# A change to a kernel

A Trainium2 kernel in raw Bass. Each change is traced through the code before it is run; then its result is given, and at the end why.

## The inputs

From the reference program:

~~~python
D_MODEL = 1024
BATCH = 1
SEQ = 512
DEPTH = 2
DEC_BATCH = 8
DEC_SEQ = 1
PAST_LEN = 2048
PAGE_SIZE = 128
N_A_LAYERS = DEPTH // 2
N_B_LAYERS = DEPTH - N_A_LAYERS
SSM_GROUP = 16
SSM_GROUPS = D_MODEL // SSM_GROUP
SSM_STATE = 64
DT_MIN = 0.001
DT_MAX = 0.1
N_HEADS = 16
QK_NOPE = 64
QK_ROPE = 32
V_HEAD = 64
Q_LORA = 512
KV_LORA = 256
ROPE_THETA = 10000.0
Q_BLOCK = 128
SM_SCALE = 1.0 / math.sqrt(QK_NOPE + QK_ROPE)
NEG_INF = -1e30
PEER_HEADS = 8
N_KEYS = 128
N_EXPERTS = N_KEYS * N_KEYS
PEER_D_KEY = 256
PEER_TOPK = 16
PEER_TOKEN_BLOCK = 128
EPS = 1e-6
kernel_name = "yoco_s5_mla_peer_adaln_step"
~~~

The reference program's inputs, by name, type and shape:

~~~text
x_prompt: float32 [1, 512, 1024]
x_sample: float32 [8, 1, 1024]
state_ssm_re: float32 [1, 8, 64, 64]
state_ssm_im: float32 [1, 8, 64, 64]
cache_kv_latent: float32 [160, 128, 256]
cache_k_rope: float32 [160, 128, 32]
page_table: int32 [8, 16]
c_prompt: float32 [1, 1024]
c_sample: float32 [8, 1024]
w_mod: float32 [2, 1024, 6144]
b_mod: float32 [2, 6144]
g_norm: float32 [2, 2, 1024]
ssm_a_re: float32 [1, 64, 64]
ssm_a_im: float32 [1, 64, 64]
ssm_log_dt: float32 [1, 64]
ssm_b_re: float32 [1, 64, 64, 16]
ssm_b_im: float32 [1, 64, 64, 16]
ssm_c_re: float32 [1, 64, 16, 64]
ssm_c_im: float32 [1, 64, 16, 64]
ssm_d: float32 [1, 1024]
ssm_w_glu: float32 [1, 1024, 2048]
w_mod_kv: float32 [1024, 2048]
b_mod_kv: float32 [2048]
g_kv_norm: float32 [1024]
w_dkv: float32 [1024, 256]
g_ckv: float32 [256]
w_kr: float32 [1024, 32]
w_ukv: float32 [256, 16, 128]
w_dq: float32 [1, 1024, 512]
g_cq: float32 [1, 512]
w_uq: float32 [1, 512, 1536]
w_o: float32 [1, 1024, 1024]
peer_w_q: float32 [2, 1024, 2048]
peer_keys: float32 [2, 8, 2, 128, 128]
peer_u: float32 [2, 16384, 1024]
peer_v: float32 [2, 16384, 1024]
w_mod_final: float32 [1024, 2048]
b_mod_final: float32 [2048]
g_final: float32 [1024]
~~~

## The kernel

This version passes the check below. Parts that the changes do not touch are left out, as marked.

~~~python
from contextlib import ExitStack
import numpy as np
import concourse.bass as bass
from concourse import mybir
F32 = mybir.dt.float32
I32 = mybir.dt.int32
U32 = mybir.dt.uint32
ALU = mybir.AluOpType
ACT = mybir.ActivationFunctionType
AX = mybir.AxisListType
P = 128
D = 1024
KD = D // P
SEQ = 512
NTILE = SEQ // P
NB = 8
NC9 = 1 + NB
# ... lines 18 to 25 left out
PH = 8
# ... lines 27 to 30 left out
RING = 6
SGRP = 8
NH = 16
NOPE = 64
ROPE = 32
# ... lines 36 to 38 left out
KVL = 256
PAST = 2048
SM_SCALE = QKD ** -0.5
NR = G // RG
MB = 512
NMB = 32
# ... lines 45 to 51 stand in the diff
        sem_names = {}
        def sem(name):
            sem_names[name] = ctx.enter_context(nc.semaphore(name))
# ... lines 55 to 58 left out
        def at(off, n, p0=0, p1=P):
            assert off + n <= ARENA, (off, n)
            return arena[p0:p1, off:off + n]
        def scratch(name, shape):
            return nc.dram_tensor(name, shape, F32, kind="Internal").ap()
        mod_dram = scratch("mod_rows", (NC9, NMB * MB))
# ... lines 65 to 75 left out
        SILU = o; o += KD * NC9
        ONES = o; o += 16
        STAT = o; o += 64
        MODB = o; o += 2 * MB
        LAMT = o; o += 8 * (G // 2)
        ST0 = o; o += 2 * (G // 2) * NB
        MODO = MODB
        R32 = 32
# ... lines 84 to 86 left out
        TOEP = o; o += G * P
# ... lines 88 to 95 left out
        assert o <= ARENA, o
# ... lines 97 to 101 left out
        assert NPAB <= 2304 and 2304 + 2 * D <= G * UC
# ... lines 103 to 105 left out
        assert CBT + TC * G <= PARC
# ... lines 107 to 112 left out
        MOD_PLACES = [[(TOEP, TOEP + HALF_MOD), (TOEP + 2 * HALF_MOD, TOEP + 3 * HALF_MOD)],
                      [(BLX, BLX + HALF_MOD), (BLX + 2 * HALF_MOD, HX)]]
        ident = at(IDENT, P)
        MQ4 = MB // 4
        def mod_bank(b, q, one=False):
            return psum[R32 * q:R32 * q + NC9, 7 if one else 6 + b, 0:MQ4]
        silu = at(SILU, KD * NC9).rearrange("p (k r) -> p k r", k=KD)
        ones = at(ONES, 16)
# ... lines 121 to 151 left out
        HALF = G // 2
# ... lines 153 to 159 left out
        s_modw = [sem(f"mod_weights_loaded{i}") for i in range(2)]
        s_modmm = [sem(f"mod_products_done{i}") for i in range(2)]
        s_modev = [sem(f"mod_rows_copied{i}") for i in range(2)]
# ... lines 163 to 165 left out
        s_modst = [sem(f"mod_rows_stored{i}") for i in range(2)]
# ... lines 167 to 205 left out
        def norm_no(stage, j):
            return NORMS.index((stage, j)) + 1
# ... lines 208 to 213 left out
        def row_no(passes, stage, j):
            slot = row_slot(stage, j)
            mine = [(q, m) for q in passes[:passes.index(stage) + 1] for m in range(5 if q != stage else j + 1)
                    if row_slot(q, m) == slot and not (passes is LOADS and (q, m) in NOT_LOADED)]
            return 16 * sum(4 if row == ("residual", 4) else 1 for row in mine)
        ROUNDS = ([("m", 0), ("m", 1), ("s", 0)] + [("u", r) for r in range(NR)]
                  + [("i", 0), ("k", 0), ("m", 2), ("i", 1), ("k", 1), ("m", 3), ("i", 2), ("k", 2), ("i", 3), ("k", 3)]
                  + [("t", r) for r in range(NR)] + [("y", r) for r in range(NR)])
# ... lines 222 to 229 stand in the diff
            mine = [key for key in ROUNDS if WHO[key[0]] == who]
            for n, key in enumerate(mine):
                copied[key] = (who, n + 1)
# ... lines 233 to 235 left out
        def half_of(key):
            kind, r = key
            return r % 2 if kind == "y" else int(kind in "is")
# ... lines 239 to 243 left out
        def mods_between(key):
            return [divmod(MOD_FIRST + n, 2) for n, after in enumerate(MOD_AFTER) if after == key]
        def pairs(eng, first, last, pair):
            if first == 0:
                for b in range(2):
                    pair(0, b, True)
            with eng.Fori(first // 2 + (first == 0), last // 2) as i:
# ... lines 251 to 256 left out
        assert 4 * HALF * NSEG + HALF * NB <= ARENA - MS - D and 2 * SEG * HALF <= D
# ... lines 258 to 382 left out
        def peer_plan(layer):
# ... lines 384 to 417 left out
            first = [[] for _ in range(64)]
# ... lines 419 to 508 left out
        SUB = o; o += 1 + NB
# ... lines 510 to 526 left out
        MX = o; o += 2 * D
        MH = o; o += 2 * D
        MHT = o; o += 2 * D
# ... lines 530 to 535 left out
        FX, FSC, FSH = MX + D, MH, MHT
# ... lines 537 to 541 left out
        CK0 = o; o += KVL * 16
        ROWK = KVL * 16
        ROWR = ROPE * 16
        CK = [CK0, QTM, QTM + ROWK + ROWR]
# ... lines 546 to 566 left out
        CKR = [MHT + D, CK[1] + ROWK, CK[2] + ROWK]
# ... lines 568 to 626 left out
        s_kvs = [sem(f"latents_stored{i}") for i in range(2)]
# ... lines 628 to 638 left out
        s_ktr = sem("rotary_keys_spread")
        s_vp = sem("value_products")
        s_vc = sem("values_copied")
        s_fl = sem("first_rows_and_mods_loaded")
# ... lines 643 to 654 left out
        s_x3 = sem("attention_out_ready")
        s_pix = sem("page_rows_ready")
        s_ck = [sem(f"cache_rows_landed{i}") for i in range(3)]
# ... lines 658 to 681 left out
        def _(sp):
            sp.dma_start(at(SILU, KD * NC9), a["c_t"]).then_inc(s_in, 16)
# ... lines 684 to 689 left out
            sp.dma_start(at(GBC, D), a["g_norm"][0:1, :].partition_broadcast(P)).then_inc(s_mods5, 16)
            sp.dma_start(at(XS, D, 0, NB), a["x_sample"]).then_inc(s_x5, 16)
            def mod_loads(first, last, places):
                def pair(i, b, fresh=False):
                    w = a["w_mod"][bass.ds(2 * i + b, 1), :, :].rearrange("o p n -> (o p) n")
                    for k in range(2):
                        if not fresh:
                            sp.wait_ge(s_modmm[b], 2 * i - 1 + k)
                        sp.dma_start(at(places[b][k], HALF_MOD), w[:, k * HALF_MOD:(k + 1) * HALF_MOD]
                                     ).then_inc(s_modw[b], 16)
                    sp.dma_start(at(MODB + b * MB, MB, 0, 1), a["b_mod"][bass.ds(2 * i + b, 1), :]
                                 ).then_inc(s_modw[b], 16)
                pairs(sp, first, last, pair)
            mod_loads(0, MOD_S5 + 2, MOD_PLACES[0])
            for b in range(2):
                sp.wait_ge(s_modst[b], 16 * (MOD_S5 // 2))
            sp.dma_start(mod_s, mod_dram[0:1, 0:D].partition_broadcast(P)).then_inc(s_mods5, 16)
            sp.dma_start(mod_a, mod_dram[0:1, D:2 * D].partition_broadcast(P)).then_inc(s_mods5, 16)
            sp.dma_start(at(SHS, D, 0, NB), mod_dram[1:NC9, 0:D]).then_inc(s_mods5, 16)
            sp.dma_start(at(SCS, D, 0, NB), mod_dram[1:NC9, D:2 * D]).then_inc(s_mods5, 16)
            mod_loads(MOD_S5 + 2, MOD_ONE, MOD_PLACES[0])
# ... lines 711 to 728 stand in the diff
            sp.wait_ge(s_wglu, 16)
            sp.wait_ge(s_mm, len(ROUNDS))
            for q in (1, 2):
# ... lines 732 to 734 left out
            sp.dma_start(at(PMOD, 2 * D), mod_dram[0:1, 3 * D:5 * D].partition_broadcast(P)).then_inc(s_pmod, 16)
            sp.dma_start(at(PTMP, D), a["g_norm"][1:2, :].partition_broadcast(P)).then_inc(s_pmod, 16)
# ... lines 737 to 752 left out
            def glu_beside_experts():
# ... lines 754 to 762 left out
                sp.dma_start(at(PMOD + 2 * D, D), mod_dram[0:1, 5 * D:6 * D].partition_broadcast(P)
                             ).then_inc(s_pmod, 16)
                sp.dma_start(at(PMOD + 3 * D, 3 * D, 0, NB), mod_dram[1:NC9, 3 * D:6 * D]).then_inc(s_pmod, 16)
# ... lines 766 to 772 stand in the diff
                sp.dma_start(at(HSP, D), a["g_norm"][2 * layer + 1:2 * layer + 2, :].partition_broadcast(P)
                             ).then_inc(s_pmod, 16)
            def final_loads():
                sp.dma_start(at(FMOD, 2 * D), mod_dram[0:1, 14 * D:16 * D].partition_broadcast(P)
                             ).then_inc(s_mm1, 16)
                sp.dma_start(at(FG, D), a["g_final"].partition_broadcast(P)).then_inc(s_mm1, 16)
            def peer_weights(layer, m):
                n_ = KD * HQ // 4
                sp.dma_start(at(WQ + m * n_, n_), a["peer_wq"][layer][:, m * n_:(m + 1) * n_]
                             ).then_inc(s_pw if layer == 0 or m == 1 else s_lw if m else s_fl, 16)
            def peer_keys(layer):
                sp.dma_start(at(KEYS, 2 * PH * P), a["peer_keys"][layer]).then_inc(s_k1, 16)
            def peer_tiles(layer, x_in, xs_in, x_out, xs_out):
# ... lines 786 to 805 left out
                for b in range(5):
                    t = t0 + b
                    if b == 3 and layer:
                        sp.wait_ge(s_ph, t + 1)
                        sp.dma_start(at(FMODS, 2 * D, 0, NB), mod_dram[1:NC9, 14 * D:16 * D]).then_inc(s_mm1, 16)
                    if b == 3:
# ... lines 812 to 815 left out
                        for q in range(NB):
                            sp.dma_start(at(HSP, D, 16 * q, 16 * q + 16),
                                         ph_dram[q:q + 1, :].partition_broadcast(16)).then_inc(s_shb, 16)
# ... lines 819 to 839 left out
                    store(t)
                if layer:
                    for j in (3, 4):
# ... lines 843 to 849 stand in the diff
            def gains(rows):
                for m, src in enumerate((a["g_kv_norm"], a["g_norm"][2:3, :])):
                    sp.dma_start(at(AMHT[m] if rows == P else SGAIN + m * D, D, 0, rows),
                                 src.partition_broadcast(rows)).then_inc(s_mm1, 16)
# ... lines 854 to 856 left out
            def latent_store(j):
# ... lines 858 to 861 left out
                sp.dma_start(kd, kvr[:, 0:KVL]).then_inc(s_kvs[j % 2], 16)
                sp.dma_start(rd, kvr[:, KVL:KVC]).then_inc(s_kvs[j % 2], 16)
# ... lines 864 to 866 left out
            def attention_weights():
# ... lines 868 to 876 left out
                sp.dma_start(at(GCKV, KVL), a["g_ckv"].partition_broadcast(P)).then_inc(s_mw, 16)
                sp.dma_start(at(GCQ, QL), a["g_cq"].partition_broadcast(P)).then_inc(s_mw, 16)
# ... lines 879 to 897 left out
            def attention_sync():
# ... lines 899 to 907 left out
                for dst, src, rows in ((WK, "w_k", P), (WV, "w_v", P), (WKT, "w_kt", NOPE)):
                    n_ = a[src].shape[1]
                    sp.dma_start(at(dst, n_, 0, rows), a[src]).then_inc(s_lw, 16)
# ... lines 911 to 914 left out
                sp.dma_start(at(MH, D), mod_dram[0:1, 8 * D:9 * D].partition_broadcast(P)).then_inc(s_mw, 16)
                for g in range(4):
                    sp.dma_start(at(MH + D, 256, 32 * g, 32 * g + NB),
                                 mod_dram[1:NC9, 8 * D + 256 * g:8 * D + 256 * (g + 1)]).then_inc(s_mw, 16)
                for j in range(5):
# ... lines 920 to 925 left out
                    else:
                        for g in range(4):
                            sp.dma_start(at(X4, 256, 32 * g, 32 * g + NB), x2s_dram[:, 256 * g:256 * (g + 1)]
# ... lines 929 to 940 stand in the diff
                sp.wait_ge(s_cs, NB)
                peer_weights(1, 1)
# ... lines 943 to 946 left out
                peer_weights(1, 3)
                attention_store(4)
# ... lines 949 to 954 stand in the diff
                    sp.dma_start(x3_dram[P * j:P * (j + 1)], at(MX + (j % 2) * D, D)).then_inc(s_rst[j % 2], 16)
                    return
# ... lines 957 to 964 left out
        def _(pool):
            pool.memset(ones, 1.0).then_inc(s_const, 1)
            pool.wait_ge(s_h5, 2)
            pool.memset(u2[:, :, CH:UC], 0.0).then_inc(s_tz, 1)
            pool.dma_start(mod_a, a["ssm_d"].partition_broadcast(P)).then_inc(s_dld, 16)
            wait_copied(pool, ("s", 0))
            pool.memset(u2[96:P - GP, :, CH + NB:UC], 0.0).then_inc(s_tz, 1)
            for b in range(2):
                pool.wait_ge(s_modmm[b], MOD_ONE)
            for c in range(1, 4):
                pool.memset(toep[32 * c:32 * c + 32, :, 0:32 * c], 0.0).then_inc(s_tz, 1)
            def gather(t, m, ix):
# ... lines 977 to 982 left out
                pool.indirect_dma_start(ring[r], None, a[f"peer_uv{t // 5}"],
                                        bass.IndirectOffsetOnAxis(ap=ix, axis=0)).then_inc(landed[r], 16)
            def peer_gathers(layer):
# ... lines 986 to 990 left out
                        gather(t, m, idx[:, m:m + 1])
                ixs = at(IXS, SGRP).bitcast(I32)
# ... lines 993 to 1000 stand in the diff
            def attention_pool():
                pool.wait_ge(s_tqh, 5)
                pool.wait_ge(s_tlc, 10)
                pool.tensor_copy(kt_[NOPE:QKD], at(KRT, SEQ, NOPE, QKD).unsqueeze(1).to_broadcast([ROPE, NH, SEQ])
                                 ).then_inc(s_ktr, 1)
                rows = at(SUB + 1, NB).bitcast(I32)
# ... lines 1007 to 1015 stand in the diff
                    if b >= 3:
                        pool.wait_ge(s_cpv, b - 2)
                    ck = CK[b % 3]
                    pool.indirect_dma_start(at(ck, ROWK), None, a["cache_kv"],
                                            bass.IndirectOffsetOnAxis(ap=rows[:, b:b + 1], axis=0)
                                            ).then_inc(s_ck[b % 3], 16)
                    pool.indirect_dma_start(at(CKR[b % 3], ROWR), None, a["cache_kr"],
                                            bass.IndirectOffsetOnAxis(ap=rows[:, b:b + 1], axis=0)
                                            ).then_inc(s_ck[b % 3], 16)
# ... lines 1025 to 1030 left out
        def _(act):
# ... lines 1032 to 1037 left out
            act.activation(at(SILT, KD * NC9), at(SILU, KD * NC9), ACT.Exp, scale=-1.0).then_inc(s_silu, 1)
# ... lines 1039 to 1052 left out
            def mod_copy(i, b, fresh=False, one=False):
                if not fresh:
                    act.wait_ge(s_modst[b], 16 * i)
                act.wait_ge(s_modmm[b], 2 * i + 2)
                for q in range(4):
                    ins = act.activation(at(MODO + b * MB + MQ4 * q, MQ4, R32, R32 + NC9), mod_bank(b, q, one),
                                         ACT.Copy)
                    ins.then_inc(s_modev[b], 1)
                act.wait_ge(s_modev[b], 4 * i + 4)
                act.dma_start(mod_dram[:, bass.ds((2 * i + b) * MB, MB)],
                              at(MODO + b * MB, MB, R32, R32 + NC9)).then_inc(s_modst[b], 16)
            def mod_evac(first, last):
                pairs(act, first, last, mod_copy)
            mod_evac(0, MOD_S5)
# ... lines 1067 to 1070 left out
            for gp in range(2):
                rows = slice(64 * gp, 64 * gp + 64)
                for m, t in enumerate((TC, 1)):
                    for k, (src, sign) in enumerate(((pw_re, 1.0), (pw_re, 1.0), (pw_im, -1.0), (pw_im, 1.0))):
                        c0 = (4 * m + k) * HALF
                        act.activation(lamt[rows, c0:c0 + HALF], src[rows, t, gp:G:2], ACT.Copy, scale=sign
# ... lines 1077 to 1079 left out
            mod_evac(MOD_S5, MOD_FIRST)
            for key in ROUNDS[:round_no[("y", 0)]]:
                kind, r = key
                if WHO[kind] == "V":
                    for pair in mods_between(key):
# ... lines 1085 to 1091 stand in the diff
                ps = half(key)
                if kind == "u":
                    for s in range(2):
# ... lines 1095 to 1100 left out
                elif kind == "t":
                    out = toep.rearrange("p (r g) m -> p r g m", r=NR)
                    src = ps.rearrange("p r (g m) -> p r g m", g=4)
                    for c in range(4):
                        rows, t0 = slice(32 * c, 32 * c + 32), 32 * c
                        ins = act.activation(out[rows, :, 4 * r:4 * r + 4, t0:P], src[rows, :, :, t0:P], ACT.Copy)
                        if c < 3:
                            link(ins)
                elif kind == "s":
# ... lines 1110 to 1115 left out
                elif kind == "k":
# ... lines 1117 to 1121 left out
                        act.wait_ge(s_blp, 3)
                        act.wait_ge(s_lam, 16)
                    ins = act.activation(minb[r % 2].rearrange("p (b g) m -> p b (g m)", b=4), ps, ACT.Copy)
# ... lines 1125 to 1139 stand in the diff
            act.activation(hx[:, :, CH:CH + NB], at(MA, G * NB).rearrange("p (g b) -> p g b", g=G), ACT.Copy
                           ).then_inc(s_hx, 1)
            act.wait_ge(s_out, 32)
# ... lines 1143 to 1162 left out
            def peer_squares(t):
                R = rows_of(t)
                if t == 5:
                    act.wait_ge(s_fl, 48)
# ... lines 1167 to 1336 left out
            def latent_squares(j, m):
# ... lines 1338 to 1340 left out
                if j == 4:
                    rows = slice(32 * m, 32 * m + NB)
                    act.activation(at(SJUNK + 512 * m, n_, rows.start, rows.stop), psum[rows, 1, 0:n_], ACT.Square,
                                   accum_out=stat[rows, 18 + m:19 + m]).then_inc(s_lsq, 1)
# ... lines 1345 to 1409 left out
            def attention_act():
# ... lines 1411 to 1424 left out
                        if c == 0:
                            link(ins)
                    ins.then_inc(s_qlc, 1)
# ... lines 1428 to 1433 stand in the diff
                    pp = at(PPB[n_ % 4], w)
                    act.activation(pp, psum[:, SCORE_BANKS[n_ % 3], 0:w], ACT.Exp,
                                   bias=stat[:, 32 + n_ % 2:33 + n_ % 2], accum_out=at(SUMS + n_ % 16, 1)
# ... lines 1437 to 1486 left out
        def _(dve):
# ... lines 1488 to 1512 left out
            dve.tensor_tensor(at(SILU, KD * NC9), at(SILU, KD * NC9), e, ALU.mult).then_inc(s_silu, 1)
# ... lines 1514 to 1672 left out
            for i in range(1, SEG):
                done = 2 + 5 * (i - 1)
                pair_ = [P, NSEG, 2 * HALF]
                own, cross = (lamt[:, c0:c0 + 2 * HALF].unsqueeze(1).to_broadcast(pair_) for c0 in (0, 2 * HALF))
# ... lines 1677 to 1705 left out
            for k, fac in ((0, nli), (1, li)):
                tt(tx, st0[:, k], lr, ALU.mult)
                tt(si[:, k], si[:, k], tx, ALU.add)
                tt(tx, st0[:, 1 - k], fac, ALU.mult)
                if k == 0:
# ... lines 1711 to 1717 stand in the diff
            for r in range(NR):
                dve.wait_ge(s_mm, round_no[("y", r)] + 1)
                ps = half(("y", r)).rearrange("p b (g t q) -> p (b g) t q", g=4, t=TC)
# ... lines 1721 to 1729 left out
            def peer_mods(layer, rows, gain):
                sc = at(PMOD + (D if rows == P else 4 * D), D, 0, rows)
                return dve.scalar_tensor_tensor(out=sc, in0=sc, scalar=1.0, in1=at(gain, D, 0, rows), op0=ALU.add,
# ... lines 1733 to 1737 left out
            def glu_sum(u):
# ... lines 1739 to 1744 left out
                for c in quarters:
                    rows = slice(0, P) if j < 4 else slice(32 * c, 32 * c + NB)
# ... lines 1747 to 1749 left out
                    ins = dve.scalar_tensor_tensor(out=y, in0=gate[u % 2][rows], scalar=1.0,
                                                   in1=psum[rows, unit_bank(u), 0:256], op0=ALU.add, op1=ALU.mult)
# ... lines 1752 to 1795 left out
            def peer_shifted(t):
                R = rows_of(t)
                if t == 5:
                    dve.wait_ge(s_fl, 64)
                    dve.tensor_tensor(at(FX, D), at(FX, D), at(FSH, D), ALU.add).then_inc(s_ph, 1)
# ... lines 1801 to 1816 left out
            def peer_top(t, h, part):
                R = P
                last = PH // heads_of(t)
# ... lines 1820 to 1848 left out
                else:
# ... lines 1850 to 1854 left out
                    dve.scalar_tensor_tensor(out=idx, in0=ab[:, 0:TOPK], scalar=float(N_KEYS),
                                             in1=ab[:, TOPK:2 * TOPK], op0=ALU.mult, op1=ALU.add
                                             ).then_inc(s_idx, last)
                    dve.wait_ge(s_idx, 8 * t + last * (h + 1))
# ... lines 1859 to 2016 left out
            def latents(j, part):
                R = rows5(j)
                m_ = ROPE // 2
                if part == 0:
# ... lines 2021 to 2025 left out
                    if j >= 2:
                        dve.wait_ge(s_kvs[j % 2], 32 * (j // 2))
# ... lines 2028 to 2054 left out
            def attention_dve():
# ... lines 2056 to 2058 left out
                dve.tensor_scalar(pages.bitcast(I32), at(ROT, NB), 8.0, at(SUB, 1), ALU.mult, ALU.add
                                  ).then_inc(s_pix, 1)
# ... lines 2061 to 2099 left out
                for b in range(NB):
# ... lines 2101 to 2113 left out
                    if b == 1:
                        dve.wait_ge(s_fl, 48)
# ... lines 2116 to 2187 left out
            def attention_out(j):
# ... lines 2189 to 2195 left out
                dve.tensor_tensor(x, x, y, ALU.add).then_inc(s_x3, 1)
# ... lines 2197 to 2200 left out
        def _(pe):
            def mod_pair(places, one=False):
                def pair(i, b, fresh=False):
                    pe.wait_ge(s_modw[b], 48 * i + 48)
                    if not fresh:
                        pe.wait_ge(s_modev[b], 4 * i)
                    if one:
                        pe.wait_ge(s_modev[1 - b], 4 * (i + b))
                    w = [at(place, HALF_MOD).rearrange("p (k n) -> p k n", k=KD // 2) for place in places[b]]
                    for k in range(KD):
                        for q in range(4):
                            ins = pe.matmul(mod_bank(b, q, one), silu[:, k, :], w[k // 4][:, k % 4, MQ4 * q:MQ4 * (q + 1)],
                                            start=(k == 0), stop=False, skip_group_check=True)
                        if k == KD // 2 - 1:
                            ins.then_inc(s_modmm[b], 1)
                    for q in range(4):
                        ins = pe.matmul(mod_bank(b, q, one), ones[0:1, 0:NC9], at(MODB + b * MB + MQ4 * q, MQ4, 0, 1),
                                        start=False, stop=True, skip_group_check=True)
                    ins.then_inc(s_modmm[b], 1)
                return pair
            def mod_products(first, last, places):
                pairs(pe, first, last, mod_pair(places))
            def responses(ps, n_):
                for c in range(4):
                    for odd in range(2):
                        t0 = GP * (2 * c + odd)
                        for r in range(NR):
                            out = ps[32 * c:32 * c + 32, r, :].rearrange("p (g m) -> p g m", g=4)
                            ins = pe.matmul(out[:, :, t0:P], at(EYE - GP * odd, 32, 32 * r, 32 * r + GP),
                                            ksb[r][:, 4 * n_:4 * n_ + 4, 0:P - t0], start=(odd == 0), stop=(odd == 1),
                                            skip_group_check=True)
                ins.then_inc(s_mm, 1)
            pe.wait_ge(s_silu, 2)
            pe.wait_ge(s_const, 1)
            mod_products(0, MOD_FIRST, MOD_PLACES[0])
            for no, (kind, r) in enumerate(ROUNDS):
# ... lines 2237 to 2243 stand in the diff
                if key == ("m", 0):
                    pe.wait_ge(s_in, 32)
                    pe.wait_ge(s_blp, 3)
                if kind == "s":
# ... lines 2248 to 2251 left out
                    ins.then_inc(s_mm, 1)
                    for pair in mods_between(key):
                        mod_pair(MOD_PLACES[0], True)(*pair)
# ... lines 2255 to 2263 stand in the diff
                if kind == "i":
                    wait_copied(pe, ("m", r))
                    if r == 0:
                        pe.wait_ge(s_tz, 2)
# ... lines 2268 to 2274 stand in the diff
                    g = RG * r + gl
                    bank, slot = divmod(gl, 6 if kind == "i" else 4)
                    if kind == "u":
                        ins = pe.transpose(ps[0:64, bank, P * slot:P * (slot + 1)],
                                           h5[:, g].rearrange("p j q -> p (j q)"), ident)
                    elif kind == "k":
                        ins = pe.matmul(ps[0:GP, bank, P * slot:P * (slot + 1)], bl[:, g, TC - 1, :],
                                        cl[:, g, 0:TC, :], start=True, stop=True)
                    elif kind == "m":
                        ins = pe.transpose(ps[:, bank, P * slot:P * (slot + 1)],
                                           bl[:, g].rearrange("p s q -> p (s q)"), ident)
                    elif kind == "i":
# ... lines 2287 to 2293 left out
                for pair in mods_between(key):
                    mod_pair(MOD_PLACES[0], True)(*pair)
# ... lines 2296 to 2355 left out
            def peer_query(t, m, q):
                R = rows_of(t)
                if q == 0:
# ... lines 2359 to 2364 left out
                    if (t, m) == (5, 0):
                        pe.wait_ge(s_fl, 80)
# ... lines 2367 to 2417 left out
            def expert_value(t, m):
                R, n_ = rows_of(t), slot_no(t, m)
                r, last = n_ % RING, m == slots_of(t) - 1
# ... lines 2421 to 2423 left out
                if t % 5 < 4:
                    for c in range(2):
                        for i in range(4):
                            rows = slice(32 * i, 32 * i + 32)
# ... lines 2428 to 2565 left out
            def head_transposes(j, part):
                R = rows5(j)
                if part == 0:
                    pe.wait_ge(s_qr, j + 1)
                for h in range(8 * part, 8 * part + 8):
                    ins = pe.transpose(psum[0:QKD, 4 + h // 4, P * (h % 4):P * (h % 4) + R],
# ... lines 2572 to 2577 stand in the diff
                for m in range(4):
                    for g in range(4):
                        h = 4 * g + m
                        ins = pe.matmul(psum[32 * g:32 * g + NB, 4 + m // 2, KVL * (m % 2):KVL * (m % 2 + 1)],
                                        qts[0:NOPE, h, :], wkt[:, h, :], start=True, stop=True, skip_group_check=True)
# ... lines 2583 to 2608 left out
                pe.wait_ge(s_ktr, 1)
                for n_ in range(NTILE * NH + 4):
                    if n_ < NTILE * NH:
# ... lines 2612 to 2618 left out
                        pe.matmul(psum[:, bank, 0:w], qtm[0:QKD, h, P * i:w], kt_[0:QKD, h, 0:w], start=True,
                                  stop=False, skip_group_check=True)
                        pe.matmul(psum[:, bank, P * i:w], ident, at(MASK, P), start=False, stop=True,
                                  skip_group_check=True).then_inc(s_S, 1)
                    if n_ >= 5 and n_ % 2:
                        pair_outputs((n_ - 5) // 2)
                    if 3 <= n_ < NTILE * NH + 3:
# ... lines 2626 to 2628 left out
                            pe.wait_ge(s_Tc, m - 1)
                        for k in range(m // NH + 1):
                            ins = pe.transpose(psum[:, 2 + m % 2, P * k:P * (k + 1)],
# ... lines 2632 to 2640 stand in the diff
                pe.wait_ge(s_x3, 4)
                pe.wait_ge(s_rq, 4)
                for c in range(2):
# ... lines 2644 to 2686 left out
                for r in range(2):
                    for g in range(4):
                        b = 4 * r + g
                        pe.matmul(psum[32 * g:32 * g + 32, 2, KVL * r:KVL * (r + 1)], at(SW + b * 32, 32), acc[:, b, :],
                                  start=True, stop=False, skip_group_check=True)
                    for g in range(4):
                        b = 4 * r + g
                        ins = pe.matmul(psum[32 * g:32 * g + NH, 2, KVL * r:KVL * (r + 1)],
                                        at(WNM + b * NH, NH, 0, NB), at(KVR[0], KVL, 0, NB), start=False, stop=True,
                                        skip_group_check=True)
# ... lines 2697 to 2703 left out
                for m in range(4):
                    for c in range(2):
                        for g in range(4):
                            h = 4 * g + m
                            ins = pe.matmul(psum[32 * g:32 * g + NB, 0, VH * m:VH * (m + 1)], olt[:, c, h, :],
                                            wv[:, c, VH * h:VH * (h + 1)], start=(c == 0), stop=(c == 1),
                                            skip_group_check=True)
                ins.then_inc(s_mg, 1)
                sample_project()
            def pair_outputs(p):
# ... lines 2714 to 2718 left out
                if h == 8 and i:
                    pe.wait_ge(s_x3, i)
# ... lines 2721 to 2726 left out
            def cache_turn(b, n_):
                group = 9 * b + n_
                ck = CK[b % 3]
                if n_ == 0:
                    pe.wait_ge(s_ck[b % 3], 32 * (b // 3 + 1))
                if group >= 4:
                    pe.wait_ge(s_ctv if group % 2 else s_cta, (group - 4) // 2 + 1)
                for j in range(4):
                    if n_ < 8:
                        rows = at(ck + (4 * (n_ // 2) + j) * KVL + P * (n_ % 2), P)
                    else:
                        rows = at(CKR[b % 3] + j * P, P)
                    ins = pe.transpose(psum[:, group % 4, P * j:P * (j + 1)], rows, ident)
                ins.then_inc(s_ct, 1)
            def cache_scores(b):
                last = 9 * b + 8
                pe.wait_ge(s_cta, last // 2 + 1)
                pe.wait_ge(s_ctv, (last + 1) // 2)
# ... lines 2745 to 2747 left out
                for c in range(2):
                    for g in range(4):
                        pe.matmul(outs[g], qlt[:, c, b, :], kts[b % 2][:, c, 512 * g:512 * (g + 1)], start=(c == 0),
                                  stop=False, skip_group_check=True)
                for j in range(4):
                    for g in range(4):
                        ins = pe.matmul(outs[g][:, P * j:P * (j + 1)], qrz[:, b, j, :],
                                        krs[b % 2][:, P * g:P * (g + 1)], start=False, stop=(j == 3),
                                        skip_group_check=True)
                ins.then_inc(s_cs, 1)
            def project(j):
                if j:
                    pe.wait_ge(s_x3, j)
# ... lines 2761 to 2768 left out
            def sample_project():
# ... lines 2770 to 2775 left out
                for k in range(KD):
                    for g in range(4):
                        ins = pe.matmul(psum[32 * g:32 * g + NB, 2, 0:256], ot[:, k, :],
                                        wo[:, k, 256 * g:256 * (g + 1)], start=(k == 0), stop=(k == KD - 1),
                                        skip_group_check=True)
# ... lines 2781 to 2784 left out
def host_inputs(i):
    f = lambda x: np.ascontiguousarray(x)
    i = {k: np.asarray(v) for k, v in i.items()}
    arr = {}
    c9 = np.concatenate([i["c_prompt"], i["c_sample"]], 0)
    arr["c_t"] = f(c9.T.reshape(KD, P, NC9).transpose(1, 0, 2)).reshape(P, KD * NC9)
# ... lines 2791 to 2799 stand in the diff
        cols.append(twice(i[n][0].transpose(1, 0, 2).reshape(N, G * GP)))
    for n in ("ssm_c_re", "ssm_c_im"):
        cols.append(twice(i[n][0].transpose(2, 0, 1).reshape(N, G * GP)))
    arr["s5_par"] = f(np.concatenate(cols, 1))
    arr["x_prompt"] = i["x_prompt"][0]
    arr["x_sample"] = i["x_sample"][:, 0]
    arr["g_norm"] = i["g_norm"].reshape(4, D)
    arr["ssm_d"] = i["ssm_d"].reshape(1, D)
    st = np.stack([i["state_ssm_re"][0], i["state_ssm_im"][0]])
    arr["state_x"] = f(st.transpose(0, 3, 2, 1)).reshape(P, G, NB)
    arr["state_g"] = f(st.reshape(2, NB, G // 2, 2, N).transpose(3, 4, 0, 2, 1)).reshape(P, G * NB)
    wg = i["ssm_w_glu"][0].reshape(KD, P, 2, 4, 256)
    arr["w_glu"] = f(wg.transpose(1, 3, 0, 2, 4)).reshape(P, KD * 2 * D)
    arr["peer_wq"] = f(i["peer_w_q"].reshape(2, KD, P, 4, HQ // 4).transpose(0, 2, 3, 1, 4)).reshape(2, P, KD * HQ)
    arr["peer_keys"] = f(i["peer_keys"].transpose(0, 4, 1, 2, 3)).reshape(2, P, 2 * PH * P)
    for l in range(2):
        arr[f"peer_uv{l}"] = np.concatenate([i["peer_u"][l], i["peer_v"][l]], 1)
    arr["w_dkv"] = f(np.concatenate([i["w_dkv"], i["w_kr"]], 1).reshape(KD, P, KVL + ROPE).transpose(1, 0, 2)
                     ).reshape(P, -1)
    arr["w_dq"] = f(i["w_dq"][0].reshape(KD, P, QL).transpose(1, 0, 2)).reshape(P, -1)
    arr["w_uq"] = f(i["w_uq"][0].reshape(QL // P, P, NH * QKD).transpose(1, 0, 2)).reshape(P, -1)
    ukv = i["w_ukv"].reshape(2, P, NH, NOPE + VH)
    arr["w_k"] = f(ukv[..., :NOPE].transpose(1, 0, 2, 3)).reshape(P, -1)
    arr["w_v"] = f(ukv[..., NOPE:].transpose(1, 0, 2, 3)).reshape(P, -1)
    arr["w_kt"] = f(i["w_ukv"][..., :NOPE].transpose(2, 1, 0)).reshape(NOPE, -1)
    arr["w_o"] = f(i["w_o"][0].reshape(KD, P, D).transpose(1, 0, 2)).reshape(P, -1)
    inv = (np.float32(10000.0) ** (-np.arange(0, ROPE, 2, dtype=np.float32) / np.float32(ROPE))).astype(np.float32)
    pos = np.concatenate([np.arange(SEQ), np.full(P, PAST)]).astype(np.float32)
    ang = pos[:, None] * inv
    cs = np.stack([np.cos(ang), np.sin(ang)], 1).astype(np.float32).reshape(5, P, ROPE).transpose(1, 0, 2)
    mask = np.where(np.arange(P)[None] <= np.arange(P)[:, None], 0, -1e30)
    smask = np.tile(np.where(np.eye(NB) > 0, 0, -1e30).reshape(1, -1), (P, 1))
    arr["rope_mask"] = np.concatenate([cs.reshape(P, -1), mask, smask, np.arange(P)[:, None] % 8], 1
                                      ).astype(np.float32)
    arr["pages"] = f(np.repeat(i["page_table"], 8, 1).T).astype(np.int32)
    arr["g_ckv"], arr["g_cq"] = i["g_ckv"].reshape(1, KVL), i["g_cq"].reshape(1, QL)
    arr["g_kv_norm"], arr["g_final"] = i["g_kv_norm"].reshape(1, D), i["g_final"].reshape(1, D)
    arr["cache_kv"] = i["cache_kv_latent"].reshape(-1, 16 * KVL)
    arr["cache_kr"] = i["cache_k_rope"].reshape(-1, 16 * ROPE)
    return arr
def kernel(**inputs):
# ... lines 2841 to 2844 left out
    a = {n: nc.dram_tensor(n, x.shape, mybir.dt.from_np(x.dtype), kind="ExternalInput").ap()
# ... lines 2846 to 2848 left out
    for n, shape in outs.items():
        a[n] = nc.dram_tensor(n, shape, F32, kind="ExternalOutput").ap()
    program(nc, a)
    r = run_bass_kernel_spmd(nc, [arrays], core_ids=[0]).results[0]
    p = r["out_ssm_p"].reshape(2, N, 2, G // 2).transpose(2, 3, 0, 1).reshape(2, 1, 1, G, N)
    s = r["out_ssm_s"].reshape(2, N, 2, G // 2, NB).transpose(2, 4, 3, 0, 1).reshape(2, 1, NB, G, N)
# ... lines 2855 to 2857 left out
~~~

## The check

Each version is built for the chip and then run in the instruction-level simulator with its race detector on. The run must end, and the outputs must be finite and agree with the reference within bounds. A version can fail by a data race, a semaphore race, a deadlock, NaN or inf, wrong values, a read of memory that it has not written, or a refusal by the build. The simulator fills memory that was never written with NaN and refuses most reads of bytes that still belong to an earlier tile.

## Change 1, to the kernel above

~~~diff
--- before.py
+++ after.py
@@ -45,7 +45,8 @@
 MOD_S5 = 4
 MOD_FIRST = 6
 MOD_ROUNDS = 22
-MOD_ONE = 26
+MOD_ONE = 22
+LATE = NMB - MOD_ONE
 HALF_MOD = KD * MB // 2
 def program(nc, a):
     with ExitStack() as ctx:
@@ -222,8 +223,18 @@
         WHO = {"u": "A", "k": "A", "m": "A", "i": "V", "s": "A", "t": "A", "y": "V"}
         MOD_AFTER = [("m", 0), ("m", 1), ("s", 0), ("u", 0), ("u", 1), ("u", 2), ("u", 3), ("k", 0),
                      ("m", 2), ("i", 1), ("k", 1), ("m", 3), ("i", 2), ("k", 2), ("i", 3), ("k", 3)]
-        MOD_BEHIND = (0, 1, 3)
-        assert MOD_FIRST + len(MOD_AFTER) == MOD_ROUNDS and MOD_ONE + 2 * len(MOD_BEHIND) == NMB
+        assert MOD_FIRST + len(MOD_AFTER) == MOD_ROUNDS == MOD_ONE
+        LATE_AFTER = [7, 14, 18, 27, 31, 34, 43, 46, 50, 60]
+        assert len(LATE_AFTER) == LATE
+        LATE_TURNS = [3, 6, 9]
+        def late_loaded(d):
+            return 24 * MOD_ONE + 32 * d
+        def late_done(d):
+            return MOD_ONE + d
+        def late_copied(d):
+            return 2 * MOD_ONE + 4 * d
+        def late_stored(d):
+            return 8 * MOD_ONE + 16 * d
         round_no = {key: n for n, key in enumerate(ROUNDS)}
         copied = {}
         for who in "AV":
@@ -711,18 +722,17 @@
             sp.dma_start(at(ST0, 2 * HALF * NB), a["state_g"]).then_inc(s_stg, 16)
             sp.wait_ge(s_mm, round_no[("k", NR - 1)] + 1)
             sp.wait_ge(s_sk, 1)
-            mod_loads(MOD_ONE, NMB, MOD_PLACES[1])
             sp.wait_ge(s_scd, 1)
             sp.dma_start(at(MA, G * NB), a["state_x"].rearrange("p g b -> p (g b)")).then_inc(s_st0, 16)
             for b in range(2):
-                sp.wait_ge(s_modmm[b], NMB)
+                sp.wait_ge(s_modmm[b], MOD_ONE)
             sp.dma_start(at(WGLU0, QW), a["w_glu"][:, 0:QW]).then_inc(s_wglu, 16)
             sp.wait_ge(s_scd, 1)
             sp.dma_start(a["out_ssm_p"], hpx[:, CH, 0:2 * HALF]).then_inc(s_out, 16)
             sp.wait_ge(s_scd, 2)
             sp.dma_start(a["out_ssm_s"], at(SJ + CH * G, NB * G)).then_inc(s_out, 16)
             for b in range(2):
-                sp.wait_ge(s_modst[b], 16 * (NMB // 2))
+                sp.wait_ge(s_modst[b], 16 * (MOD_ONE // 2))
             sp.wait_ge(s_hx, 5)
             sp.dma_start(at(GA, D), mod_dram[0:1, 2 * D:3 * D].partition_broadcast(P)).then_inc(s_x5, 16)
             sp.dma_start(at(GAS, D, 0, NB), mod_dram[1:NC9, 2 * D:3 * D]).then_inc(s_x1r, 16)
@@ -766,7 +776,7 @@
                 sp.wait_ge(s_out, 32 + 48)
                 sp.dma_start(at(HSP, D, 0, NB), a["g_norm"][1:2, :].partition_broadcast(NB)).then_inc(s_pmod, 16)
             def peer_loads(layer):
-                c0 = (layer * 6 + 3) * D
+                c0 = (layer * 8 + 3) * D
                 sp.dma_start(at(PMOD, 3 * D), mod_dram[0:1, c0:c0 + 3 * D].partition_broadcast(P)
                              ).then_inc(s_pmod, 16)
                 sp.dma_start(at(PMOD + 3 * D, 3 * D, 0, NB), mod_dram[1:NC9, c0:c0 + 3 * D]).then_inc(s_pmod, 16)
@@ -843,7 +853,7 @@
                         sp.wait_ge(s_rst[row_slot(stage, j)], row_no(STORES, stage, j))
             def mod_rows(rows, done):
                 r = slice(0, 1) if rows == P else slice(1, NC9)
-                for m, c0 in ((0, 12 * D), (2, 6 * D)):
+                for m, c0 in ((0, 9 * D), (2, 6 * D)):
                     src = mod_dram[r, c0:c0 + 2 * D]
                     sp.dma_start(at((MMOD if rows == P else SMOD) + m * D, 2 * D, 0, rows),
                                  src.partition_broadcast(P) if rows == P else src).then_inc(done, 16)
@@ -929,12 +939,22 @@
                                          ).then_inc(s_rld[0], 16)
                     if j >= 1:
                         attention_store(j - 1)
+                    if j == 0:
+                        sp.wait_ge(s_pix, 1)
+                        sp.wait_ge(s_ktr, 1)
+                        sp.wait_ge(s_kvs[1], 64)
+                        late_mod_loads(0, LATE_TURNS[0])
+                    elif j < 3:
+                        late_mod_loads(LATE_TURNS[j - 1], LATE_TURNS[j])
+                    elif j == 3:
+                        late_mod_loads(LATE_TURNS[2], LATE)
                 sp.wait_ge(s_rst[1], row_no(STORES, "residual", 3))
                 sp.dma_start(at(FX, D), x3_dram[0:P]).then_inc(s_fl, 16)
-                sp.dma_start(at(FSC, D), mod_dram[0:1, 10 * D:11 * D].partition_broadcast(P)).then_inc(s_fl, 16)
+                sp.wait_ge(s_modst[0], late_stored(LATE))
+                sp.dma_start(at(FSC, D), mod_dram[0:1, 12 * D:13 * D].partition_broadcast(P)).then_inc(s_fl, 16)
                 sp.dma_start(at(FSH, D), a["g_norm"][3:4, :].partition_broadcast(P)).then_inc(s_fl, 16)
                 sp.wait_ge(s_fm, 1)
-                sp.dma_start(at(FSH, D), mod_dram[0:1, 9 * D:10 * D].partition_broadcast(P)).then_inc(s_fl, 16)
+                sp.dma_start(at(FSH, D), mod_dram[0:1, 11 * D:12 * D].partition_broadcast(P)).then_inc(s_fl, 16)
                 sp.wait_ge(s_cs, NB - 1)
                 sp.wait_ge(s_ph, 6)
                 peer_weights(1, 0)
@@ -949,6 +969,13 @@
                 for i in range(2):
                     sp.wait_ge(s_rst[i], row_no(STORES, "residual", 4 - i))
                     sp.wait_ge(s_kvs[i], 32 * (3 - i))
+            def late_mod_loads(first, last):
+                for d in range(first, last):
+                    if d:
+                        sp.wait_ge(s_modmm[0], late_done(d))
+                    sp.dma_start(at(CK0, KD * MB), a["w_mod"][MOD_ONE + d]).then_inc(s_modw[0], 16)
+                    sp.dma_start(at(MODB + d % 2 * MB, MB, 0, 1), a["b_mod"][MOD_ONE + d:MOD_ONE + d + 1, :]
+                                 ).then_inc(s_modw[0], 16)
             def attention_store(j):
                 sp.wait_ge(s_x3, j + 1)
                 if j < 4:
@@ -993,8 +1020,16 @@
                 pool.wait_ge(s_sld, 16 * (layer + 1))
                 for m in range(SGRP):
                     gather(5 * layer + 4, m, ixs[:, m:m + 1])
-            def scaled_probabilities():
+            def first_pages(rows):
+                pool.indirect_dma_start(at(CK0, ROWK), None, a["cache_kv"],
+                                        bass.IndirectOffsetOnAxis(ap=rows[:, 0:1], axis=0)).then_inc(s_ck[0], 16)
+                pool.indirect_dma_start(at(CKR[0], ROWR), None, a["cache_kr"],
+                                        bass.IndirectOffsetOnAxis(ap=rows[:, 0:1], axis=0)).then_inc(s_ck[0], 16)
+            def scaled_probabilities(rows):
                 for n_ in range(NTILE * NH):
+                    if n_ == LATE_AFTER[-1] + 1:
+                        pool.wait_ge(s_modmm[0], late_done(LATE))
+                        first_pages(rows)
                     pp = at(PPB[n_ % 4], P * (n_ // NH + 1))
                     pool.wait_ge(s_rc, n_ + 1)
                     pool.tensor_scalar(pp, pp, at(SUMS + n_ % 16, 1), None, ALU.mult).then_inc(s_sc, 1)
@@ -1007,9 +1042,9 @@
                 pool.wait_ge(s_pix, 1)
                 pool.wait_ge(s_ktr, 1)
                 pool.wait_ge(s_kvs[1], 64)
-                for b in range(NB):
+                scaled_probabilities(rows)
+                for b in range(1, NB):
                     if b == 1:
-                        scaled_probabilities()
                         pool.wait_ge(s_pv, NTILE * NH // 2)
                     if b == 3:
                         pool.wait_ge(s_rz, 1)
@@ -1085,7 +1120,6 @@
                         mod_copy(*pair, one=True)
                     continue
                 if key == ("t", 0):
-                    mod_evac(MOD_ROUNDS, MOD_ONE)
                     for b in range(2):
                         act.wait_ge(s_modmm[b], MOD_ONE)
                 act.wait_ge(s_mm, round_no[key] + 1)
@@ -1125,15 +1159,12 @@
                 ins.then_inc(s_evA, 1)
                 for pair in mods_between(key):
                     mod_copy(*pair, one=True)
-                if kind == "t" and r in MOD_BEHIND:
-                    for b in range(2):
-                        mod_copy(MOD_ONE // 2 + MOD_BEHIND.index(r), b)
                 if kind == "s":
                     act.wait_ge(s_cn, 1)
                     act.activation(cl[0:64, :, 0, :], c_re[0:64], ACT.Copy).then_inc(s_clr, 1)
                     act.activation(cl[64:P, :, 0, :], c_im[64:P], ACT.Copy, scale=-1.0).then_inc(s_clr, 1)
             act.wait_ge(s_scd, 1)
-            act.wait_ge(s_modmm[1], NMB)
+            act.wait_ge(s_modmm[1], MOD_ONE)
             wait_copied(act, ("t", NR - 1))
             act.activation(hxv[0:64, 0], hpv[0:64, 0], ACT.Copy).then_inc(s_hx, 1)
             act.wait_ge(s_st0, 16)
@@ -1428,6 +1459,17 @@
                 for n_ in range(NTILE * NH):
                     i, h = divmod(n_, NH)
                     w = P * (i + 1)
+                    if n_ - 1 in LATE_AFTER:
+                        d = LATE_AFTER.index(n_ - 1)
+                        act.wait_ge(s_modmm[0], late_done(d + 1))
+                        if d >= 2:
+                            act.wait_ge(s_modst[0], late_stored(d - 1))
+                        for q in range(4):
+                            act.activation(at(MODO + d % 2 * MB + MQ4 * q, MQ4, R32, R32 + NC9), mod_bank(0, q),
+                                           ACT.Copy).then_inc(s_modev[0], 1)
+                        act.wait_ge(s_modev[0], late_copied(d + 1))
+                        act.dma_start(mod_dram[:, (MOD_ONE + d) * MB:(MOD_ONE + d + 1) * MB],
+                                      at(MODO + d % 2 * MB, MB, R32, R32 + NC9)).then_inc(s_modst[0], 16)
                     act.wait_ge(s_nm, n_ + 1)
                     if n_ >= 4:
                         act.wait_ge(s_T, n_ - 3)
@@ -1711,7 +1753,7 @@
                     tt(si[:, k], si[:, k], tx, ALU.add)
                 else:
                     dve.tensor_tensor(si[:, k], si[:, k], tx, ALU.add).then_inc(s_scd, 1)
-            dve.wait_ge(s_modmm[1], NMB)
+            dve.wait_ge(s_modmm[1], MOD_ONE)
             wait_copied(dve, ("t", NR - 1))
             for gp, k in ((1, 0), (0, 1), (1, 1)):
                 dve.tensor_copy(hxv[64 * k:64 * k + 64, gp], hpv[64 * gp:64 * gp + 64, k]).then_inc(s_hx, 1)
@@ -2237,7 +2279,6 @@
                 key = kind, r
                 if key == ("t", 0):
                     wait_copied(pe, ("i", NR - 1))
-                    mod_products(MOD_ROUNDS, MOD_ONE, MOD_PLACES[0])
                 if round_before(no):
                     wait_copied(pe, round_before(no))
                 ps = half(key)
@@ -2255,9 +2296,6 @@
                     continue
                 if kind == "t":
                     responses(ps, r)
-                    if r in MOD_BEHIND:
-                        for b in range(2):
-                            mod_pair(MOD_PLACES[1])(MOD_ONE // 2 + MOD_BEHIND.index(r), b)
                     continue
                 if key == ("k", 0):
                     pe.wait_ge(s_clr, 3)
@@ -2268,7 +2306,7 @@
                         wait_copied(pe, ("u", NR - 1))
                 if kind == "y" and r == 0:
                     for b in range(2):
-                        pe.wait_ge(s_modev[b], 2 * NMB)
+                        pe.wait_ge(s_modev[b], 2 * MOD_ONE)
                     pe.wait_ge(s_hx, 5)
                     pe.wait_ge(s_tz, 5)
                 for gl in range(RG):
@@ -2572,6 +2610,21 @@
                                        at(MQ + QKD * h, QKD, 0, R), ident[0:R, 0:R])
                 if part:
                     ins.then_inc(s_tqh, 1)
+            def late_mod_products(d):
+                pe.wait_ge(s_modw[0], late_loaded(d + 1))
+                if d:
+                    pe.wait_ge(s_modev[0], late_copied(d))
+                if d in LATE_TURNS:
+                    pe.wait_ge(s_x3, LATE_TURNS.index(d) + 1)
+                w = at(CK0, KD * MB).rearrange("p (k n) -> p k n", k=KD)
+                for k in range(KD):
+                    for q in range(4):
+                        pe.matmul(mod_bank(0, q), silu[:, k, :], w[:, k, MQ4 * q:MQ4 * (q + 1)],
+                                  start=(k == 0), stop=False, skip_group_check=True)
+                for q in range(4):
+                    ins = pe.matmul(mod_bank(0, q), ones[0:1, 0:NC9], at(MODB + d % 2 * MB + MQ4 * q, MQ4, 0, 1),
+                                    start=False, stop=True, skip_group_check=True)
+                ins.then_inc(s_modmm[0], 1)
             def attention_pe():
                 pe.wait_ge(s_lw, LATE_HEADS)
                 pe.wait_ge(s_tqhc, 5)
@@ -2632,9 +2685,13 @@
                                                at(PPB[m % 4] + P * k, P), ident)
                         ins.then_inc(s_T, 1)
                     if n_ % NH == 4 and NH < n_ < NTILE * NH:
+                        pe.wait_ge(s_modev[0], late_copied(LATE_TURNS[n_ // NH - 1]))
                         project(n_ // NH - 1)
+                    if n_ in LATE_AFTER:
+                        late_mod_products(LATE_AFTER.index(n_))
                 for n_ in range(4):
                     cache_turn(0, n_)
+                pe.wait_ge(s_modev[0], late_copied(LATE))
                 project(3)
                 for n_ in range(4, 9):
                     cache_turn(0, n_)
@@ -2791,9 +2848,11 @@
     arr["consts"] = np.concatenate([np.eye(P), np.tile(np.arange(TOPK), (P, 1)),
                                     np.arange(P)[:, None] // 16 == np.arange(NB)[None], np.zeros((P, GP)),
                                     np.arange(P)[:, None] % 32 == np.arange(32)[None]], 1).astype(np.float32)
-    w = np.concatenate([i["w_mod"][0], i["w_mod"][1], i["w_mod_kv"], i["w_mod_final"]], 1)
+    w = np.concatenate([i["w_mod"][0], i["w_mod"][1][:, :3 * D], i["w_mod_kv"], i["w_mod"][1][:, 3 * D:],
+                        i["w_mod_final"]], 1)
     arr["w_mod"] = f(w.reshape(KD, P, NMB, MB).transpose(2, 1, 0, 3)).reshape(NMB, P, KD * MB)
-    arr["b_mod"] = np.concatenate([i["b_mod"][0], i["b_mod"][1], i["b_mod_kv"], i["b_mod_final"]]).reshape(NMB, MB)
+    arr["b_mod"] = np.concatenate([i["b_mod"][0], i["b_mod"][1][:3 * D], i["b_mod_kv"], i["b_mod"][1][3 * D:],
+                                   i["b_mod_final"]]).reshape(NMB, MB)
     twice = lambda x: np.concatenate([x, x], 0)
     cols = [twice(i["ssm_a_re"][0].T), twice(i["ssm_a_im"][0].T), np.broadcast_to(i["ssm_log_dt"][0][None], (P, G))]
     for n in ("ssm_b_re", "ssm_b_im"):
~~~

### Trace

1. Hunks in order:
- Constants: `MOD_ONE` 26 to 22, `LATE` = 10.
- `MOD_BEHIND` goes; `LATE_AFTER`, `LATE_TURNS` and four count helpers arrive.
- SP, S5 stage: the loads into `MOD_PLACES[1]` go; waits on `s_modmm` and `s_modst` drop to `MOD_ONE`.
- `peer_loads`, `mod_rows`, FSC, FSH: new columns of `mod_dram`.
- `attention_sync`: late loads into CK0 and MODB (`s_modw[0]`); FSC waits on `s_modst[0]`.
- Pool: the first page gather moves into `scaled_probabilities`.
- ACT: evacuations of rounds 22 to 31 go; a late copy and store enter `attention_act`.
- DVE: one lower wait.
- PE: products behind rounds go; `late_mod_products` uses PSUM bank 6; `project` gains waits.
- Host: `w_mod` and `b_mod` are reordered.

2. Do the helpers meet the counts left by the early part? Twenty-two blocks are eleven per parity. `s_modw[0]` gets 48 each, 528 = 24*22. `s_modmm[0]` gets 2 each, 22. `s_modev[0]` gets 4 each, 44 = 2*22. `s_modst[0]` gets 16 each, 176 = 8*22. The late parts add 32, 1, 4 and 16 per d, as the helpers state.

3. Columns. The new order is layer 0 at 0 to 6D, three parts of layer 1 at 6D to 9D, kv at 9D to 11D, the rest of layer 1 at 11D to 14D, final at 14D. `MOD_ONE` = 22 blocks of 512 is 11D. `mod_rows` takes 9D and 6D; `peer_loads` takes (8+3)D = 11D for layer 1 and 3D for layer 0; FSC takes 12D where 10D stood, FSH 11D where 9D stood; MH still takes 8D and final 14D. Weights and biases are concatenated alike, so values agree.

4. Removed S5 work. `("t", 0)` on ACT and the Pool zeroing of `toep` wait for `s_modmm` 22 on both parities, so the weights in `MOD_PLACES[0]` have been read. The `y` round waits `2 * MOD_ONE` = 44 on both `s_modev`, which is reached. `sp.dma_start(at(WGLU0, QW)` formerly waited for 32, which also implied round t3 on PE; it now waits for 22. Where WGLU0 lies is left out, so this stays unjudged.

5. Late loads. d=0 waits `s_pix`, `s_ktr` and `s_kvs[1]` 64, the waits Pool used before gathering into CK0. The size KD*MB is 4096 and ROWK is 256*16 = 4096. For d=1 SP waits `late_done(1)` = 23, product 0 done; for d=9, 31. Only one block is in flight, and PE waits the full 560 for d=0 and 848 for d=9. No partial total is used on `s_modw[0]`. CK0 is then given to the gather only after Pool's `late_done(LATE)` = 32.

6. Is there a cycle? PE issues d=0 after n_=7 and ACT copies it at its n_=8, needing no later PE work. At n_=20 PE waits `late_copied(3)` = 56 before `project(0)`; ACT gives it at n_=19, where its earlier exps need only scores and transposes already issued. d=3 at n_=27 waits `s_x3` 1, from `project(0)`. d=6 at 43 waits 2, d=9 at 60 waits 3, each after the project at 36 and 52. SP loads d=3 after `attention_store(0)`, which also needs only `s_x3` 1. Pool stops at n_=61 for product 9, issued by PE at the end of iteration 60, whose transpose is m=57. The last copy is at ACT's n_=61, inside 64, and `project(3)` follows. No cycle appears in the printed lines.

7. Bank 6. Late products write `mod_bank(0, q)`, four quadrants of bank 6. Products wait for the previous copy (`s_modev[0]`), `project` waits for the copies before it, and the first product of each later turn waits `s_x3`. That orders the shared use if the project writes bank 6; the transposes in the loop use 2 and 3. SCORE_BANKS and the banks of `pair_outputs` are left out. Likewise it is not shown whether SILU, ONES and MODB survive until attention.

8. MODO and its stores. The copy for d writes MODO + d%2*MB. The guard is `if d >= 2: act.wait_ge(s_modst[0], late_stored(d - 1))`, and every store, whatever d's parity, does `.then_inc(s_modst[0], 16)`. Trips: d=0 stores with no wait, bringing the semaphore from 176 toward 192. d=1 stores with no wait on store 0, toward 208. At d=2 ACT waits 192 and overwrites buffer 0, which store 0 reads.
Is store 0 known complete before store 1 was issued? Between them ACT waits, on the printed lines, `late_done(2)`, `s_modev[0]` and the softmax semaphores `s_nm` and `s_T`; none of these comes from the store. SP's wait on `s_modst[0]` is for 336, far later. So stores 0 and 1 can both be in flight, and 192 can be met by parts of each.

9. Does issue on one ACT queue order them? The Trainium skill's DMA page says completion is not FIFO per issuing engine and warns that two DMAs in flight on one semaphore can satisfy a wait for the first with the second's increments; it asks for one semaphore per in-flight slot. The early `mod_copy` keeps to that: `s_modst[b]` is per buffer, and it waits 16*i before reusing the buffer, so one store is in flight per semaphore. The late code has two buffers on one semaphore. The same at d=5: a wait of 176+64 = 240 while stores 3 and 4 may both be pending; at d=9, 304 with 7 and 8 pending.

10. The wait of 336 before FSC asks for the full total, so it is sound. `s_modev[0]` comes from in-order ACT instructions and each wait asks for everything issued. `s_ck[0]` receives two gathers for b=0 and 32 is the full count, with b=3 held behind `s_cpv`.

11. Weighing. Counts, columns and turn order hold on the printed lines. The fault met first is at d=2 in `attention_act`: the wait for 192 on `s_modst[0]` can be satisfied by different increments, because two unordered stores share it. The overwrite of MODO behind it would be a data race from the same cause, but the ambiguous wait comes first. Unseen placements of SILU, MODB and WGLU0 remain lesser risks. The forecast is a semaphore race; a pass would need the detector to take stores of one queue as ordered.

Verdict before the run: it fails with a semaphore race (chance of passing: 30 in 100).

### Result

The version failed with a semaphore race.

~~~text
SemaphoreRace: Activation (I-8811) waits for semaphore $113 mod_rows_stored0 >= 192, which can be met by Activation (I-8766) (incremented it to 192) and also by Activation (I-8796) (incremented it to 208): on hardware the wait may pass after either.
~~~

## Trying a fix

Steps 8 and 9 found it: `mod_rows_stored0` >= 192 is the wait at d=2, which the stores of d=0 and d=1 (I-8766, I-8796) can both meet. Each `MODO` buffer needs its own semaphore. The final 336 wait must follow the split.

~~~diff
--- before.py
+++ after.py
@@ -951,5 +951,6 @@
                 sp.wait_ge(s_rst[1], row_no(STORES, "residual", 3))
                 sp.dma_start(at(FX, D), x3_dram[0:P]).then_inc(s_fl, 16)
-                sp.wait_ge(s_modst[0], late_stored(LATE))
+                for b in range(2):
+                    sp.wait_ge(s_modst[b], late_stored(LATE // 2))
                 sp.dma_start(at(FSC, D), mod_dram[0:1, 12 * D:13 * D].partition_broadcast(P)).then_inc(s_fl, 16)
                 sp.dma_start(at(FSH, D), a["g_norm"][3:4, :].partition_broadcast(P)).then_inc(s_fl, 16)
@@ -1464,5 +1465,5 @@
                         act.wait_ge(s_modmm[0], late_done(d + 1))
                         if d >= 2:
-                            act.wait_ge(s_modst[0], late_stored(d - 1))
+                            act.wait_ge(s_modst[d % 2], late_stored(d // 2))
                         for q in range(4):
                             act.activation(at(MODO + d % 2 * MB + MQ4 * q, MQ4, R32, R32 + NC9), mod_bank(0, q),
@@ -1470,5 +1471,5 @@
                         act.wait_ge(s_modev[0], late_copied(d + 1))
                         act.dma_start(mod_dram[:, (MOD_ONE + d) * MB:(MOD_ONE + d + 1) * MB],
-                                      at(MODO + d % 2 * MB, MB, R32, R32 + NC9)).then_inc(s_modst[0], 16)
+                                      at(MODO + d % 2 * MB, MB, R32, R32 + NC9)).then_inc(s_modst[d % 2], 16)
                     act.wait_ge(s_nm, n_ + 1)
                     if n_ >= 4:
~~~

Both semaphores start at 176. The waits at d=2 and d=3 ask for 192 on their own semaphore, where only store 0 or store 1 has been issued, and each later wait likewise comes before the next store of its parity. SP waits for 256 on both, the full five stores each. The remaining risks are a second fault in placements not printed, such as `SILU`, `MODB` or the use of bank 6. They weigh less than the closed fault. Chance of passing: 77 in 100.

The patched version passed the check.

The run confirms that the three edits clear the race and that no second fault shows in the check; the patched version was not run on a chip. The patch cures the fault. It gives up no overlap: two late stores may still be pending, one per semaphore. "Each `MODO` buffer needs its own semaphore" is too strong: keeping one store in flight on the shared one would also serve. The printed lines show no other place to mend.

## Why change 1 failed

The deciding rule is in the Trainium skill's DMA page: two DMAs in flight on one semaphore can fill the first one's count with the second's increments. Before the change, `mod_copy` used `s_modst[b]` with a wait for `16 * i`, so each buffer had one store in flight on its own semaphore.

The result on a chip could be wrong. By the page's HWDGE rule a nine-row store has k = 9, so each posts 7 at issue. Two stores then give 14 of the 16, and the count may be reached while engines still move store 0. The copy could then overwrite rows still being read (not run).

The trace in hindsight. The forecast was right. Step 8 decided it, by running d=0, 1 and 2 and finding both earlier stores without a wait. Step 9 added that one ACT queue does not order their completion. Steps 4 and 7 left WGLU0, SILU, ONES, MODB and the score banks open as left-out lines; the patched version keeps those lines unchanged and passes, which settles them for the check only. The MODO overwrite named in step 11 is gone in the patched version, since each late copy from d=2 on waits for the last store from its own buffer.

To carry over. When alternating buffers are stored by DMA under one shared semaphore, check at each wait how many stores can be pending. Where two or more can be, a wait for less than the total issued identifies no particular store; an increment ordered after those that the wait counts, or after the wait itself, does no harm.
